# A change to a kernel

A Trainium2 kernel in raw Bass for eight cores. Each change is traced through the code before it is run; then its result is given, and at the end why.

## The inputs

From the reference program:

~~~python
D_MODEL = 1024
BATCH = 8
SEQ = 2048
DEPTH = 1
DEC_BATCH = 32
DEC_SEQ = 16
S5_GROUP = 16
S5_GROUPS = 32
S5_WIDTH = S5_GROUP * S5_GROUPS
S5_STATE = 64
LRU_WIDTH = D_MODEL
LRU_HEADS = 16
LRU_HEAD_DIM = LRU_WIDTH // LRU_HEADS
LRU_C = 8.0
CONV_W = 4
IN_COLS = 2 * S5_WIDTH + 2 * LRU_WIDTH + 2 * D_MODEL
EPS = 1e-6
DT_MIN = 1e-3
DT_MAX = 1e-1
def setup_inputs(seed: int = 0) -> dict:
    key = jax.random.key(seed)
    ks = jax.random.split(key, 32)
    f = jnp.float32
    nrm = lambda k, s, sc: sc * jax.random.normal(k, s, f)
    x_prompt = nrm(ks[0], (BATCH, SEQ, D_MODEL), 1.0)
    x_sample = nrm(ks[1], (DEC_BATCH, DEC_SEQ, D_MODEL), 1.0)
    state_s5 = nrm(ks[2], (DEPTH, DEC_BATCH, S5_GROUPS, S5_STATE, 2), 0.3)
    state_lru = nrm(ks[3], (DEPTH, DEC_BATCH, LRU_WIDTH), 0.5)
    state_conv = nrm(ks[4], (DEPTH, DEC_BATCH, CONV_W - 1, LRU_WIDTH), 1.0)
    ln_gain = 1.0 + nrm(ks[5], (DEPTH, D_MODEL), 0.05)
    w_in = nrm(ks[6], (DEPTH, D_MODEL, IN_COLS), D_MODEL ** -0.5)
    s5_lambda_re = -0.5 * jnp.exp(nrm(ks[7], (DEPTH, S5_GROUPS, S5_STATE), 0.05))
    s5_lambda_im = (math.pi * jnp.arange(S5_STATE, dtype=f)[None, None, :]
                    + nrm(ks[8], (DEPTH, S5_GROUPS, S5_STATE), 0.02))
    s5_log_dt = jax.random.uniform(ks[9], (DEPTH, S5_GROUPS), f,
                                   math.log(DT_MIN), math.log(DT_MAX))
    s5_b_re = nrm(ks[10], (DEPTH, S5_GROUPS, S5_STATE, S5_GROUP), (2.0 * S5_GROUP) ** -0.5)
    s5_b_im = nrm(ks[11], (DEPTH, S5_GROUPS, S5_STATE, S5_GROUP), (2.0 * S5_GROUP) ** -0.5)
    s5_c_re = nrm(ks[12], (DEPTH, S5_GROUPS, S5_GROUP, S5_STATE), S5_STATE ** -0.5)
    s5_c_im = nrm(ks[13], (DEPTH, S5_GROUPS, S5_GROUP, S5_STATE), S5_STATE ** -0.5)
    s5_d = nrm(ks[14], (DEPTH, S5_GROUPS, S5_GROUP), 1.0)
    w_glu = nrm(ks[15], (DEPTH, S5_WIDTH, S5_WIDTH), S5_WIDTH ** -0.5)
    b_glu = nrm(ks[16], (DEPTH, S5_WIDTH), 0.01)
    conv_w = nrm(ks[17], (DEPTH, CONV_W, LRU_WIDTH), CONV_W ** -0.5)
    conv_b = nrm(ks[18], (DEPTH, LRU_WIDTH), 0.01)
    lru_wa = nrm(ks[19], (DEPTH, LRU_HEADS, LRU_HEAD_DIM, LRU_HEAD_DIM), LRU_HEAD_DIM ** -0.5)
    lru_ba = nrm(ks[20], (DEPTH, LRU_HEADS, LRU_HEAD_DIM), 0.01)
    lru_wx = nrm(ks[21], (DEPTH, LRU_HEADS, LRU_HEAD_DIM, LRU_HEAD_DIM), LRU_HEAD_DIM ** -0.5)
    lru_bx = nrm(ks[22], (DEPTH, LRU_HEADS, LRU_HEAD_DIM), 0.01)
    a_c = jax.random.uniform(ks[23], (DEPTH, LRU_WIDTH), f, 0.9, 0.999)
    a_base = a_c ** (1.0 / LRU_C)
    lru_lambda = jnp.log(a_base) - jnp.log1p(-a_base)
    w_pa = nrm(ks[24], (DEPTH, S5_WIDTH, D_MODEL), S5_WIDTH ** -0.5)
    w_pb = nrm(ks[25], (DEPTH, LRU_WIDTH, D_MODEL), LRU_WIDTH ** -0.5)
    w_out = nrm(ks[26], (DEPTH, D_MODEL, D_MODEL), D_MODEL ** -0.5)
    final_gain = 1.0 + nrm(ks[27], (D_MODEL,), 0.05)
    return {'x_prompt': x_prompt, 'x_sample': x_sample, 'state_s5': state_s5,
            'state_lru': state_lru, 'state_conv': state_conv, 'ln_gain': ln_gain,
            'w_in': w_in, 's5_lambda_re': s5_lambda_re, 's5_lambda_im': s5_lambda_im,
            's5_log_dt': s5_log_dt, 's5_b_re': s5_b_re, 's5_b_im': s5_b_im,
            's5_c_re': s5_c_re, 's5_c_im': s5_c_im, 's5_d': s5_d, 'w_glu': w_glu,
            'b_glu': b_glu, 'conv_w': conv_w, 'conv_b': conv_b, 'lru_wa': lru_wa,
            'lru_ba': lru_ba, 'lru_wx': lru_wx, 'lru_bx': lru_bx, 'lru_lambda': lru_lambda,
            'w_pa': w_pa, 'w_pb': w_pb, 'w_out': w_out, 'final_gain': final_gain}
~~~

## The kernel

This version passes the check below. Parts that the changes do not touch are left out, as marked.

~~~python
import numpy as np
import concourse.bass as bass
import concourse.mybir as mybir
from concourse.bass_utils import run_bass_kernel_spmd
F32 = mybir.dt.float32
BF16 = mybir.dt.bfloat16
I32 = mybir.dt.int32
AF = mybir.ActivationFunctionType
ALU = mybir.AluOpType
NCORES = 8
D = 1024
NTOK = 2048 + 64
NT, HB, NU = 704, 352, 3
NC = NT // 8
NPC = 80
NBLK, NPAIR = 17, 9
RING, AHEAD = 8, 6
NXR = 12
PAD, GB = 4, 358
NG = 2 * NT + 2 * GB
NCP = NC
TWO_PI = float(2 * np.pi)
KZ, KC, K1, K8, NK = 0, 8, 8, 15, 16
FV_CW, FV_CB, FV_BA, FV_BX, FV_LAM, FV_BG, FV_LNG, NFV = 0, 32, 40, 48, 56, 64, 68, 76
class Arena:
    def __init__(self, ap, off=0):
        self.ap = ap
        self.off = off
    def take(self, shape, dt=F32):
        n = int(np.prod(shape[1:]))
        words = (n + 1) // 2 if dt == BF16 else n
        assert self.off + words <= self.ap.shape[1], (self.off, words, self.ap.shape)
        v = self.ap[:, self.off:self.off + words]
        self.off += words
        if dt != F32:
            v = v.bitcast(dt)
        if len(shape) == 3:
            v = v.rearrange("p (a b) -> p a b", b=shape[2])
        elif len(shape) == 4:
            v = v.rearrange("p (a b c) -> p a b c", b=shape[2], c=shape[3])
        return v
class Chain:
    def __init__(self, eng, sem):
        self.eng, self.sem, self.n, self.prior = eng, sem, 0, None
    def ready(self):
        if self.prior is not None:
            self.eng.wait_ge(*self.prior)
        return self.eng
    def put(self, ins, sem=None):
        if sem is None:
            self.n += 1
            ins.then_inc(self.sem, 1)
            self.prior = (self.sem, self.n)
        else:
            ins.then_inc(sem, 1)
            self.prior = (sem, 1)
def plan():
# ... lines 58 to 62 left out
    yield "ua", 2, 0
    yield "ua", 3, 0
    yield "shin", 0, 0
    yield "za", 0, 0
    yield "za", 1, 0
    yield "norm", 4, 1
    yield "za", 2, 0
    yield "za", 3, 0
    yield "norm", 5, 1
    for i in range(4):
        yield "ua", i, 1
    yield "shin", 0, 1
    yield "norm", 6, 2
    yield "norm", 7, 2
    for q in range(4):
        yield "bct", q, 0
    yield "kv", 0, 0
    yield "z", 0, 0
    for q in range(4):
        yield "toep", q, 0
    yield "norm", 8, 2
    for i in range(4):
        yield "za", i, 1
    yield "z", 1, 0
    for i in range(4):
        yield "ua", i, 2
    yield "shin", 0, 2
    yield "y", 0, 0
    for i in range(4):
        yield "za", i, 2
    yield "z", 0, 1
    yield "y", 1, 0
    yield "shout", 0, 0
    yield from zbs(0, 6)
    yield "z", 1, 1
    yield "y", 0, 1
    yield from zbs(6, 10)
    yield "glu", 0, 0
    yield "z", 0, 2
    yield "y", 1, 1
    yield "shout", 0, 1
    yield from zbs(10, 15)
    yield "z", 1, 2
    yield "y", 0, 2
    yield from zbs(15, 20)
    yield "glu", 0, 1
    yield "y", 1, 2
    yield "shout", 0, 2
    yield from zbs(20, 24)
    for j in range(9):
        if j < 8:
            yield "ub", j, 0
        if j > 0:
            yield "gate", j - 1, 2
            yield "exp", j - 1, 0
        if j < 8:
            yield "ub", j, 1
        if j > 0:
            yield "ga", j - 1, 0
            yield "sqrt", j - 1, 0
        if j == 1:
            yield "glu", 0, 2
        if j < 8:
            yield "gate", j, 0
            yield "ub", j, 2
            yield "cast", j, 1
        if j > 0:
            yield "ga", j - 1, 1
        if j < 8:
            yield "gate", j, 1
        yield "rec", j, 0
        if j > 0:
            yield "decay", j - 1, 0
            yield "ga", j - 1, 2
    for c in range(8):
        for u in range(NU):
            if (c, u) == (7, 2):
# ... lines 140 to 142 left out
    for b in range(4, NBLK):
        yield "out", b, 0
def zbs(a, b):
    for n in range(a, b):
        yield "zb", n // 3, n % 3
FRONT = ("norm", "ua", "za", "zb", "ub", "merge", "out")
COLS = {"ua": 0, "za": 4, "ub": 8, "zb": 16, "ga": 24, "gb": 32, "pa": 40, "pb": 48}
def tables():
    front, side, ring = {}, {}, []
    nf = ns = 0
    for stage, k, u in plan():
        if stage in FRONT:
# ... lines 155 to 165 left out
def build_program():
    nc = bass.Bass("TRN2", target_bir_lowering=False)
    def din(name, shape, dt=F32):
        return nc.dram_tensor(name, list(shape), dt, kind="ExternalInput").ap()
    def dout(name, shape, dt=F32):
        return nc.dram_tensor(name, list(shape), dt, kind="ExternalOutput").ap()
    def dmid(name, shape, dt):
        return nc.dram_tensor(name, list(shape), dt, kind="Internal").ap()
    def sb(name, shape, dt=F32):
        return nc.alloc_sbuf_tensor(name, list(shape), dt).ap()
    def sem(name):
        return nc.alloc_semaphore(name)
# ... lines 178 to 190 left out
    s5c_h = din("s5c_h", [128, 2, 16, 16])
    dmask_h = din("dmask_h", [128, 512])
    ident_h = din("ident_h", [128, 128])
    kvec_h = din("kvec_h", [128, NK])
    cvec_h = din("cvec_h", [128, NC])
    st_h_h = din("st_h_h", [128, 8, 5])
    st_halo_h = din("st_halo_h", [128, 8, 5, 3])
    st_s5_h = din("st_s5_h", [128, 2, 16, 5])
# ... lines 199 to 204 left out
    hT = sb("hT", [128, 8, PAD + NTOK], BF16)
    ybz_w = sb("ybz_w", [128, 8448])
    gz_w = sb("gz_w", [128, 4224])
# ... lines 208 to 211 left out
    ident = sb("ident", [128, 128])
    identp = sb("identp", [128, 240], BF16)
# ... lines 214 to 216 left out
    hst = sb("hst", [128, 8, 5])
    halo = sb("halo", [128, 8, 5, 3])
    s5st = sb("s5st", [128, 2, 16, 5])
    statA = sb("statA", [128, 4, 4])
    statB = sb("statB", [128, NXR, 4])
    small = sb("small", [128, 364])
    R = sb("R", [128, 24512])
    slot = [nc.alloc_psum_tensor(f"slot{i}", [128, 1024], F32).ap() for i in range(4)]
# ... lines 225 to 229 left out
    A = Arena(R)
    ua = [A.take([128, 8, 4, NC], BF16) for _ in range(NU)]
# ... lines 232 to 243 left out
    A = Arena(R, T_off)
# ... lines 245 to 247 left out
    A = Arena(R, T_off)
# ... lines 249 to 257 left out
    xt = [R[:, 2816 + 1024 * i:2816 + 1024 * i + 1024] for i in range(4)]
    ln = wab_w
    b2 = glu_w[:, 0:512].rearrange("p (r a b) -> p r a b", r=2, b=16)
    c2 = glu_w[:, 512:1024].rearrange("p (r a b) -> p r a b", r=2, b=16)
    A = Arena(ybz_w, 4224)
    xsb = [A.take([128, D], BF16) for _ in range(4)]
    TA, TB = (A.take([128, 8, 8, 16]) for _ in range(2))
    Kv = TA.rearrange("p a b c -> p (a b c)")[:, 0:256].bitcast(BF16)
    A = Arena(R[:, T_off:T_end])
# ... lines 267 to 269 left out
    dmask = A.take([128, 512])
    A = Arena(R[:, K_off:])
    KA, KG, MAG = (A.take([128, 16, NK]) for _ in range(3))
# ... lines 273 to 275 left out
    CHT = A.take([128, 16, NC])
    cNI, FRC, cHS = CS.bitcast(I32), CC, CC
    A = Arena(small)
    prm = A.take([128, 3, 16])
    kvec = A.take([128, NK])
    cvec = A.take([128, NC])
# ... lines 282 to 286 left out
    front, side, wl = tables()
    place = {key: n for n, key in enumerate(wl)}
    def bc_last(ap2, n):
        return ap2.unsqueeze(2).broadcast_to([128, ap2.shape[1], n])
    def bc_mid(ap2, n):
        return ap2.unsqueeze(1).broadcast_to([128, n, ap2.shape[1]])
    def grp(ap4, two, gi):
        return ap4[two * 64:two * 64 + 64, gi, :, :].rearrange("p a b -> p (a b)")
    def rows_of(b):
        return min(128, NTOK - 128 * b), 128 * b
    def fs(key):
        return slot[front[key] % 2]
    def ss(key):
        return slot[2 + side[key] % 2]
    def halves(ps):
        return ps.rearrange("p (b x) -> p b x", b=2)[:, :, 0:HB]
    def two(ap):
        return ap.rearrange("p (b x) -> p b x", b=2)
    def unit(ap, u):
        return ap[:, NT * u:NT * u + NT]
    def wide(u):
        return HB if u < 2 else GB
    def tap_in(key, u, w):
        return fs(key).rearrange("p (b x) -> p b x", b=2)[:, :, 1 + w:1 + w + wide(u)]
    def sample_v(key):
        return fs(key)[:, 798:874].rearrange("p (s l) -> p s l", l=19)
    def part(ap, u):
        return ap[:, NT * u:NT * u + 2 * wide(u)]
    def gaps(ap):
        return ap[:, 2048:NG].rearrange("p (s l) -> p s l", l=19)
    def gated(key, u):
        return ss(key).rearrange("p (b x) -> p b x", b=2)[:, :, 0:wide(u)]
    s_par, s_ln, s_small, s_mid = (sem(n) for n in ("par", "lnl", "smalls", "mid"))
    s_glw, s_wab = sem("glw"), sem("wab")
    s_vs, s_dt, s_ka, s_mag, s_fr, s_hs, s_ch, s_hs2, s_av, s_xv, s_r8 = (
        sem(n) for n in ("vs", "dt", "ka", "mag", "fr", "hs", "ch", "hs2", "avd", "xvd", "r8d"))
    s_pw, s_gz, s_bce, s_c2, s_nc, s_kv, s_te = (
        sem(n) for n in ("pw", "gz", "bce", "c2d", "ncd", "kvd", "te"))
    s_vset = sem("vset")
    s_xl = [sem(f"xl{i}") for i in range(4)]
    s_sq, s_sd, s_rcp, s_xb, s_hT, s_pad = (sem(n) for n in ("sq", "sd", "rcp", "xb", "hTd", "pad"))
    s_f, s_s = sem("f"), sem("s")
# ... lines 329 to 335 left out
        sem(n) for n in ("zd", "z1", "v", "spf", "spd", "ge", "gsgd", "gtmd", "yg"))
    s_ub, s_hp, s_cv, s_xcb, s_xcm, s_r, s_i, s_a2, s_a, s_q, s_g1, s_gg, s_gap, s_scan, s_yb, s_hst = (
        sem(n) for n in ("ubd", "hp", "cv", "xcbd", "xcmd", "r", "i", "a2d", "a", "q", "g1", "ggd", "gapd", "scan", "ybd", "hstd"))
# ... lines 339 to 342 left out
    fdone, sdone = [], []
    for stage, k, u in plan():
# ... lines 345 to 351 left out
        elif stage == "zb":
            fdone.append((s_zb, n + 1))
        elif stage == "ub":
            fdone.append((s_cv, 3 * n + 3))
        elif stage == "ga":
            sdone.append((s_ga, n + 1))
        elif stage == "merge":
# ... lines 359 to 376 left out
    def sp(e):
        def xrload(b):
            n, r0 = rows_of(b)
            e.dma_start(out=xr[b % NXR][0:n, :], in_=x_all[r0:r0 + n, :]).then_inc(s_xr[b % NXR], 16)
        def xload(b):
            n, r0 = rows_of(b)
            if b >= 4:
                e.wait_ge(s_xb, b - 3)
            e.dma_start(out=xt[b % 4][0:n, :], in_=x_all[r0:r0 + n, :]).then_inc(s_xl[b % 4], 16)
        xload(0)
        e.dma_start(out=ln, in_=ln_h).then_inc(s_ln, 16)
        xload(1)
        xload(2)
        xload(3)
        for stage, k, u in plan():
            if stage == "norm":
                for b in range(2 * k + 4, NBLK if k == 5 else 2 * k + 6):
                    if k <= 5:
                        xload(b)
            elif stage == "shin":
                e.wait_ge(s_ua, 4 * u + 4)
                e.dma_start(out=d_u[u], in_=ua[u].rearrange("p t i c -> p t (i c)")).then_inc(s_du[u], 16)
                e.wait_ge(s_du[u], 16)
                if u > 0:
                    e.wait_ge(s_xb, NBLK)
                for t in range(8):
                    e.dma_start(out=U8[u][16 * t:16 * t + 16].rearrange("p a i c -> p a (i c)"),
# ... lines 404 to 411 left out
            elif stage == "merge" and (k, u) == (0, 2):
# ... lines 413 to 415 left out
                    xrload(b)
                e.wait_ge(s_hst, 8)
                e.dma_start(out=o_h, in_=hst).then_inc(s_out, 16)
                e.wait_ge(s_ub, 24)
                e.dma_start(out=o_halo, in_=halo).then_inc(s_out, 16)
                e.wait_ge(s_sp, 6)
                e.dma_start(out=o_s5, in_=s5st).then_inc(s_out, 16)
            elif stage == "merge" and k in (5, 6, 7) and u == 0:
                e.wait_ge(s_ma, 3 * k)
                xrload(k)
            elif stage == "out":
                if k == 4:
                    e.wait_ge(s_s, side["merge", 7, 2, 0] + 1)
                    for b in range(8, 12):
                        xrload(b)
                n, r0 = rows_of(k)
                e.wait_ge(s_fin, k + 1)
                e.dma_start(out=y_all[r0:r0 + n, :], in_=xr[k % NXR][0:n, :]).then_inc(s_yst[k % NXR], 16)
                if 4 <= k < 9:
                    e.wait_ge(s_yst[k - 4], 16)
                    xrload(k + 8)
        e.wait_ge(s_out, 48)
        for i in range(NXR):
            e.wait_ge(s_yst[i], 16 * len(range(i, NBLK, NXR)))
    def pe(e):
        def bank_ab(key):
            f = front[key]
            if f >= 2:
                e.wait_ge(*fdone[f - 2])
            return fs(key)
        def bank_cd(key):
            s = side[key]
            if s >= 2:
                e.wait_ge(*sdone[s - 2])
            return ss(key)
        def chunk(name, k, u):
            n = place[name, k]
            if u == 0:
                e.wait_ge(s_wd[n % RING], 16 * (n // RING + 1))
            return ring[n % RING].rearrange("p (a b) -> p a b", b=128)
        def win(name, k, u, out):
            w = chunk(name, k, u)
            t0 = PAD + NT * u
            for h in range(2):
                for kk in range(8):
                    m = e.matmul(out[:, 512 * h:512 * h + HB], lhsT=w[:, kk, :], rhs=hT[:, kk, t0:t0 + HB], start=kk == 0, stop=kk == 7)
                t0 += HB
            return m
        e.wait_ge(s_vset, 1)
        for stage, k, u in plan():
            key = (stage, k, u)
            n3 = 3 * k + u
            if stage == "norm":
                psv = bank_ab(key).bitcast(BF16).rearrange("p (b k t) -> p b k t", b=2, t=128)
                for b in range(2 * k, min(2 * k + 2, NBLK)):
                    n, _ = rows_of(b)
                    e.wait_ge(s_xb, b + 1)
                    for kk in range(8):
                        m = e.transpose(out=psv[:, b % 2, kk, 0:n], in_=xsb[b % 4][0:n, kk * 128:(kk + 1) * 128], identity=identp[0:n, 0:n])
                m.then_inc(s_f, 1)
            elif stage in ("ua", "za", "zb"):
                if stage == "ua" and k == 0:
                    e.wait_ge(s_hT, 3 * u + 3)
                win(stage, k, u, bank_ab(key)).then_inc(s_f, 1)
            elif stage == "ga":
                win(stage, k, u, bank_cd((stage, k, u, 0))).then_inc(s_s, 1)
            elif stage == "ub":
                if n3 == 0:
                    e.wait_ge(s_pad, 1)
                w = chunk(stage, k, u)
                out = bank_ab(key)
# ... lines 487 to 491 left out
                if u == 2:
                    for kk in range(8):
                        m = e.matmul(sample_v(key)[:, :, 3:19], lhsT=w[:, kk, :], rhs=hT[:, kk, PAD + 2048:PAD + NTOK].rearrange("p (s l) -> p s l", l=16), start=kk == 0, stop=kk == 7)
                m.then_inc(s_f, 1)
            elif stage == "bct":
                psv = bank_cd((stage, k, u, 0)).rearrange("p (g r x) -> p g r x", g=4, r=2)
                e.wait_ge(s_gz, k // 2 + 1)
                for gi in range(4):
                    for r in range(2):
                        m = e.transpose(out=psv[:, gi, r, :], in_=Gz[r][:, 4 * k + gi, :, :].rearrange("p a b -> p (a b)"), identity=ident)
                m.then_inc(s_s, 1)
# ... lines 503 to 599 left out
            elif stage == "out":
                n, r0 = rows_of(k)
                out = bank_ab(key)
                if k == 0:
                    e.wait_ge(s_wo, 128)
                e.wait_ge(s_mT, 22 + (r0 + n - 1) // NT)
                for h in range(2):
                    for kk in range(8):
                        m = e.matmul(out[0:n, 512 * h:512 * h + 512], lhsT=mT[:, kk, r0:r0 + n], rhs=w_out[:, kk, 512 * h:512 * h + 512], start=kk == 0, stop=kk == 7)
                m.then_inc(s_f, 1)
    def act(e):
        e.dma_start(out=prm, in_=s5prm_h).then_inc(s_par, 16)
        e.dma_start(out=kvec, in_=kvec_h).then_inc(s_par, 16)
        e.dma_start(out=fvec, in_=fvec_h).then_inc(s_small, 16)
        e.dma_start(out=b2, in_=s5b_h).then_inc(s_small, 16)
        e.dma_start(out=ident, in_=ident_h).then_inc(s_small, 16)
        e.dma_start(out=cvec, in_=cvec_h).then_inc(s_mid, 16)
        e.dma_start(out=c2, in_=s5c_h).then_inc(s_mid, 16)
        e.dma_start(out=dmask, in_=dmask_h).then_inc(s_mid, 16)
        e.dma_start(out=hst, in_=st_h_h).then_inc(s_mid, 16)
        e.dma_start(out=halo, in_=st_halo_h).then_inc(s_mid, 16)
        e.dma_start(out=s5st, in_=st_s5_h).then_inc(s_mid, 16)
        e.wait_ge(s_par, 32)
        e.activation(out=dt_, in_=logdt, func=AF.Exp).then_inc(s_dt, 1)
        e.wait_ge(s_ka, 1)
        e.activation(out=MAG, in_=KA, func=AF.Exp).then_inc(s_mag, 1)
        e.wait_ge(s_fr, 1)
        e.activation(out=PS_, in_=FRK, func=AF.Sin, scale=TWO_PI).then_inc(s_hs, 1)
        e.activation(out=pHS, in_=FRK, func=AF.Sin, scale=TWO_PI / 2).then_inc(s_hs, 1)
        def squares(k):
            for b in range(2 * k, min(2 * k + 2, NBLK)):
                m, _ = rows_of(b)
                st = statA[0:m, b % 4, :]
                e.wait_ge(s_xl[b % 4], 16 * (b // 4 + 1))
                if b >= 4:
                    e.wait_ge(s_f, front["norm", b // 2 - 2, (b // 2 - 2) // 3] + 1)
                    e.wait_ge(s_xb, b - 3)
                e.activation(out=xsb[b % 4][0:m, :], in_=xt[b % 4][0:m, :], func=AF.Square, accum_out=st[:, 0:1]).then_inc(s_sq, 1)
                e.wait_ge(s_sq, b + 1)
                e.activation(out=st[:, 1:2], in_=st[:, 0:1], func=AF.Sqrt, bias=1e-6, scale=1.0 / D).then_inc(s_sd, 1)
        squares(0)
        for stage, k, u in plan():
            key = (stage, k, u)
            n = 3 * k + u
            if stage in ("ua", "za", "zb", "ub", "merge"):
                e.wait_ge(s_f, front[key] + 1)
            if stage == "norm":
                if k + 1 < NPAIR:
                    squares(k + 1)
                if k == 4:
                    e.wait_ge(s_ch, 1)
                    e.activation(out=CS, in_=FRC, func=AF.Sin, scale=TWO_PI).then_inc(s_hs2, 1)
                    e.wait_ge(s_hs2, 1)
                    e.activation(out=cHS, in_=FRC, func=AF.Sin, scale=TWO_PI / 2).then_inc(s_hs2, 1)
                    e.wait_ge(s_hs2, 2)
                    e.activation(out=cHS, in_=cHS, func=AF.Square).then_inc(s_hs2, 1)
                    e.wait_ge(s_hs2, 3)
                    e.activation(out=CC, in_=cHS, func=AF.Identity, scale=-2.0, bias=1.0).then_inc(s_hs2, 1)
                    e.wait_ge(s_r8, 1)
                    e.copy(out=R8T[:, :, 1:NC], in_=bc_last(R8, NC - 1)).then_inc(s_hs2, 1)
                    e.wait_ge(s_mid, 96)
                    e.activation(out=ncim, in_=c2[:, 1, :, :], func=AF.Identity, scale=-1.0).then_inc(s_nc, 1)
                e.wait_ge(s_f, front[key] + 1)
                r0 = PAD + 256 * k
                psv = fs(key).bitcast(BF16).rearrange("p (b k t) -> p b k t", b=2, t=128)
                if k < NPAIR - 1:
                    e.copy(out=hT[:, :, r0:r0 + 256].rearrange("p k (b t) -> p b k t", b=2), in_=psv).then_inc(s_hT, 1)
                else:
                    e.copy(out=hT[:, :, r0:r0 + 64], in_=psv[:, 0, :, 0:64]).then_inc(s_hT, 1)
            elif stage == "ua":
                if u == 2:
                    e.wait_ge(s_xb, NBLK)
                e.copy(out=ua[u][:, :, k, :].rearrange("p t (b c) -> p b t c", b=2),
                       in_=halves(fs(key)).rearrange("p b (c t) -> p b t c", t=8)).then_inc(s_ua, 1)
            elif stage == "za":
                e.activation(out=unit(sza[:, k, :], u).rearrange("p (t b c) -> p b t c", t=8, b=2),
                             in_=halves(fs(key)).rearrange("p b (c t) -> p b t c", t=8), func=AF.Silu).then_inc(s_za, 1)
            elif stage == "zb":
                if n == 12:
                    e.wait_ge(s_s, side["toep", 3, 0, 0] + 1)
                e.activation(out=two(unit(szb[:, k, :], u)), in_=halves(fs(key)), func=AF.Silu).then_inc(s_zb, 1)
            elif stage == "kv":
                e.wait_ge(s_av, 1)
                e.activation(out=xv, in_=av, func=AF.Exp, scale=-1.0).then_inc(s_xv, 1)
            elif stage == "bct":
                e.wait_ge(s_s, side[stage, k, u, 0] + 1)
                e.copy(out=BcT[:, 4 * k:4 * k + 4, :, :].rearrange("p a r x -> p (a r x)"), in_=ss((stage, k, u, 0))).then_inc(s_bce, 1)
            elif stage == "toep":
                e.wait_ge(s_s, side[stage, k, u, 0] + 1)
                for h in range(2):
                    t = 2 * k + h
                    e.copy(out=Toep[:, :, 16 * t:16 * t + 16], in_=ss((stage, k, u, 0))[:, 512 * h:512 * h + 512].rearrange("p (g x) -> p g x", x=16)).then_inc(s_te, 1)
            elif stage == "y":
                for q in range(2):
                    e.wait_ge(s_s, side[stage, k, u, q] + 1)
                    psv = ss((stage, k, u, q)).rearrange("p (b x) -> p b x", b=2)[:, :, 0:HB].rearrange("p b (g c) -> p b g c", g=4)
                    e.activation(out=U8[u][:, :, 2 * k + q, :].rearrange("p (g w) c -> p w g c", w=2), in_=psv, func=AF.Gelu_apprx_tanh).then_inc(s_ge, 1)
            elif stage == "glu":
                for q in range(4):
                    e.wait_ge(s_s, side[stage, k, u, q] + 1)
                    g = halves(ss((stage, k, u, q)))
                    e.activation(out=g, in_=g, func=AF.Tanh, bias=hv[:, 24 + q:25 + q], scale=0.5).then_inc(s_gsg, 1)
            elif stage == "ub":
                s = k % 2
                if n == 0:
                    e.wait_ge(s_sp, 6)
                    e.wait_ge(s_s, side["y", 1, 2, 1] + 1)
                if u == 0 and k >= 2:
                    e.wait_ge(s_g1, k - 1)
                if u == 2:
                    e.copy(out=sample_v(key)[:, :, 0:3], in_=halo[:, k, 1:5, :]).then_inc(s_hp, 1)
                    e.wait_ge(s_hp, k + 1)
                m = e.activation(out=part(xc[s], u).rearrange("p (b x) -> p b x", b=2), in_=tap_in(key, u, 3), func=AF.Identity,
                                 scale=fvec[:, FV_CW + 4 * k + 3:FV_CW + 4 * k + 4], bias=fvec[:, FV_CB + k:FV_CB + k + 1])
                if u == 2:
                    e.copy(out=halo[:, k, 0, :], in_=fs(key)[:, 795:798])
                    m = e.copy(out=halo[:, k, 1:5, :], in_=sample_v(key)[:, :, 16:19])
                m.then_inc(s_ub, 1)
            elif stage == "gate":
                s = k % 2
                if u == 0 and k >= 2:
                    e.wait_ge(s_yb, k - 1)
                    e.wait_ge(s_hst, k - 1)
                e.wait_ge(s_s, side[stage, k, u, 0] + 1)
                e.activation(out=part(rb[s], u).rearrange("p (b x) -> p b x", b=2), in_=gated((stage, k, u, 0), u), func=AF.Tanh, bias=hv[:, k:k + 1], scale=0.5).then_inc(s_r, 1)
                e.wait_ge(s_s, side[stage, k, u, 1] + 1)
                e.activation(out=part(ig[s], u).rearrange("p (b x) -> p b x", b=2), in_=gated((stage, k, u, 1), u), func=AF.Tanh, bias=hv[:, 8 + k:9 + k], scale=0.5).then_inc(s_i, 1)
            elif stage == "cast":
                if n >= 2:
                    e.wait_ge(s_s, side["gate", (n - 2) // 3, (n - 2) % 3, 1] + 1)
                e.wait_ge(s_cv, 3 * n + 3)
                e.copy(out=xcb[n % 2][:, 0:NT], in_=part(xc[k % 2], u)).then_inc(s_xcm, 1)
            elif stage == "exp":
                e.wait_ge(s_r, 3 * k + 3)
                if k >= 1:
                    e.wait_ge(s_gg, k)
                e.activation(out=a2, in_=rb[k % 2], func=AF.Exp, scale=clam[:, k:k + 1], bias=clam[:, k:k + 1]).then_inc(s_a2, 1)
            elif stage == "sqrt":
                e.wait_ge(s_a2, k + 1)
                e.activation(out=a2, in_=a2, func=AF.Sqrt, bias=0.25, scale=-0.25).then_inc(s_q, 1)
            elif stage == "decay":
                e.wait_ge(s_a2, k + 1)
# ... lines 742 to 758 left out
            elif stage == "out":
# ... lines 760 to 762 left out
                if k == 0:
                    e.wait_ge(s_s, side["merge", 7, 1, 1] + 1)
                else:
                    e.wait_ge(s_sqB, k)
                e.activation(out=junkB[0:m, :], in_=xr[k % NXR][0:m, :], func=AF.Square, accum_out=st[:, 0:1]).then_inc(s_sqB, 1)
                e.wait_ge(s_sqB, k + 1)
                e.activation(out=st[:, 1:2], in_=st[:, 0:1], func=AF.Sqrt, bias=1e-6, scale=1.0 / D).then_inc(s_sdB, 1)
    def dve(e):
        c = Chain(e, s_vs)
        def tt(out, a, b, op, to=None):
            c.put(c.ready().tensor_tensor(out=out, in0=a, in1=b, op=op), to)
        def ts(out, a, s1, op0, s2=None, op1=None):
            if op1 is None:
                c.put(c.ready().tensor_scalar(out=out, in0=a, scalar1=s1, scalar2=None, op0=op0))
            else:
                c.put(c.ready().tensor_scalar(out=out, in0=a, scalar1=s1, scalar2=s2, op0=op0, op1=op1))
        def cp(out, a):
            c.put(c.ready().tensor_copy(out=out, in_=a))
        def norm(b):
            n, _ = rows_of(b)
            st = statA[0:n, b % 4, :]
            if b == 0:
                e.wait_ge(s_ln, 16)
            e.wait_ge(s_sd, b + 1)
            e.reciprocal(out=st[:, 2:3], in_=st[:, 1:2]).then_inc(s_rcp, 1)
            e.wait_ge(s_rcp, b + 1)
            e.scalar_tensor_tensor(out=xsb[b % 4][0:n, :], in0=xt[b % 4][0:n, :], scalar=st[:, 2:3], in1=ln[0:n, :], op0=ALU.mult, op1=ALU.mult).then_inc(s_xb, 1)
        def family(half, k0, Xre, Xim):
            G = slice(8 * half, 8 * half + 8)
            def pw(p):
                return p[:, G, k0:k0 + 8].unsqueeze(3).broadcast_to([128, 8, 8, 16])
            def bb(x):
                return x[:, G, :].unsqueeze(2).broadcast_to([128, 8, 8, 16])
            tt(TA, pw(PWre), bb(Xre), ALU.mult)
            tt(TB, pw(PWim), bb(Xim), ALU.mult)
            yield G
            tt(TA, pw(PWre), bb(Xim), ALU.mult)
            tt(TB, pw(PWim), bb(Xre), ALU.mult)
            yield G
        flat = lambda ap: ap.rearrange("p a b c -> p a (b c)")
        e.memset(hT[:, :, 0:PAD], 0.0).then_inc(s_pad, 1)
        e.memset(identp[:, 128:240], 0.0).then_inc(s_pad, 1)
        e.memset(R8T[:, :, 0:1], 0.0).then_inc(s_pad, 1)
        e.wait_ge(s_dt, 1)
        tt(are, lam_re, dt_, ALU.mult)
        tt(angt, lam_im, dt_, ALU.mult)
        ts(angt, angt, 1.0 / TWO_PI, ALU.mult)
        tt(KA, bc_last(are, NK), bc_mid(kvec, 16), ALU.mult, to=s_ka)
        tt(KG, bc_last(angt, NK), bc_mid(kvec, 16), ALU.mult)
        cp(pNI, KG)
        cp(pNF, pNI)
        tt(FRK, KG, pNF, ALU.subtract, to=s_fr)
        e.wait_ge(s_small, 48)
        c.put(c.ready().tensor_copy(out=identp[:, 0:128], in_=ident), s_vset)
        cp(FRK8, FRK[:, :, K8])
        tt(nr, lam_re, lam_re, ALU.mult)
        tt(t2, lam_im, lam_im, ALU.mult)
        tt(den, nr, t2, ALU.add)
        c.put(c.ready().reciprocal(out=den, in_=den))
        norm(0)
        e.wait_ge(s_mag, 1)
        c.put(c.ready().tensor_copy(out=R8, in_=MAG[:, :, K8]), s_r8)
# ... lines 825 to 839 left out
        tt(t1, t1, t2, ALU.subtract)
        tt(cim, t1, den, ALU.mult)
        norm(3)
        bre, bim = b2[:, 0, :, :], b2[:, 1, :, :]
        tt(Bre, bc_last(cre, 16), bre, ALU.mult)
        tt(tb, bc_last(cim, 16), bim, ALU.mult)
        tt(Bre, Bre, tb, ALU.subtract)
# ... lines 847 to 850 left out
        norm(5)
        e.wait_ge(s_mid, 96)
        tt(CHT, bc_last(FRK8, NC), bc_mid(cvec, 16), ALU.mult)
        norm(6)
# ... lines 855 to 889 left out
        c.put(c.ready().reciprocal(out=zv, in_=zv))
# ... lines 891 to 898 left out
        c.put(c.ready().scalar_tensor_tensor(out=pv, in0=pv, scalar=2.0, in1=yv, op0=ALU.mult, op1=ALU.add))
# ... lines 900 to 906 left out
        for stage, k, u in plan():
# ... lines 908 to 912 left out
            if stage == "z":
                v = 2 * u + k
                G = slice(8 * k, 8 * k + 8)
# ... lines 916 to 986 left out
            elif stage == "rec":
# ... lines 988 to 990 left out
                def tap(v, w):
                    if not new:
                        return
                    if w == 0:
                        e.wait_ge(s_ub, 3 * k + v + 1)
                    else:
                        e.wait_ge(s_cv, 9 * k + 3 * v + w)
                    o = part(xc[sn], v).rearrange("p (b x) -> p b x", b=2)
                    e.scalar_tensor_tensor(out=o, in0=tap_in(("ub", k, v), v, w), scalar=cw[w], in1=o, op0=ALU.mult, op1=ALU.add).then_inc(s_cv, 1)
                def cast(v):
                    if not new:
                        return
                    m = 3 * k + v
                    if m >= 2:
                        e.wait_ge(s_s, side["gate", (m - 2) // 3, (m - 2) % 3, 1] + 1)
                    e.wait_ge(s_cv, 3 * m + 3)
                    e.tensor_copy(out=xcb[m % 2][:, 0:2 * wide(v)], in_=part(xc[sn], v)).then_inc(s_xcb, 1)
                tap(0, 0)
# ... lines 1009 to 1030 left out
                if old:
# ... lines 1032 to 1037 left out
                    Y = szb[:, j, 2048:NTOK].rearrange("p (s l) -> p s l", l=16)
# ... lines 1039 to 1059 left out
            elif stage == "out":
                m, _ = rows_of(k)
                st = statB[0:m, k % NXR, :]
                X = xr[k % NXR][0:m, :]
# ... lines 1064 to 1070 left out
                e.wait_ge(s_rcB, k + 1)
                e.scalar_tensor_tensor(out=X, in0=X, scalar=st[:, 2:3], in1=fg[0:m, :], op0=ALU.mult, op1=ALU.mult).then_inc(s_fin, 1)
    def pool(e):
        src = {"ua": 0, "za": 4, "ub": 8, "zb": 16, "ga": 24, "gb": 32}
        def load(n):
            name, k = wl[n]
            if n >= RING:
                was, kw = wl[n - RING]
                if was in ("pa", "pb"):
                    e.wait_ge(s_s, side["merge", kw, 2, 0 if was == "pa" else 1] + 1)
                else:
                    if was == "ga":
                        e.wait_ge(s_s, side[was, kw, 2, 0] + 1)
                    else:
                        e.wait_ge(s_f, front["merge" if was == "gb" else was, kw, 2] + 1)
            if name == "pa":
                e.dma_start(out=ring[n % RING][:, 0:512], in_=w_pa_h[k]).then_inc(s_wd[n % RING], 16)
            elif name == "pb":
                e.dma_start(out=ring[n % RING], in_=w_pb_h[k]).then_inc(s_wd[n % RING], 16)
            else:
                e.dma_start(out=ring[n % RING], in_=w_in_h[src[name] + k]).then_inc(s_wd[n % RING], 16)
        for n in range(4):
            load(n)
        e.wait_ge(s_xb, 4)
        for n in range(4, RING):
            load(n)
        for stage, k, u in plan():
# ... lines 1098 to 1107 left out
            if stage == "z" and u == 1 and k == 0:
                e.wait_ge(s_c2, 4)
                e.wait_ge(s_kv, 2)
                e.dma_start(out=w_glu, in_=w_glu_h).then_inc(s_glw, 16)
                e.wait_ge(s_xb, NBLK)
                e.dma_start(out=wa_bd, in_=wa_h).then_inc(s_wab, 16)
                e.dma_start(out=wx_bd, in_=wx_h).then_inc(s_wab, 16)
# ... lines 1115 to 1130 left out
_CACHE = {}
def _host_layout(inp, core):
    f = np.float32
    g = lambda k: np.asarray(inp[k], dtype=f)
    b0 = 4 * core
    d = {}
    d["x_all"] = np.ascontiguousarray(np.concatenate([g("x_prompt")[core], g("x_sample")[b0:b0 + 4].reshape(64, D)], axis=0))
    return d
# ... lines 1139 to 1170 left out
    def gp_layout(a):
        sh = a.shape[2:]
        a = a.reshape(16, 2, 64, *sh)
        perm = (1, 2, 0) + tuple(range(3, 3 + len(sh)))
        return np.ascontiguousarray(a.transpose(*perm).reshape(128, 16, *sh))
# ... lines 1176 to 1208 left out
def kernel(**inputs):
# ... lines 1210 to 1220 left out
    R = res.results
# ... lines 1222 to 1224 left out
    def s5_out(o, idx):
        a = o[:, :, :, idx].reshape(2, 64, 2, 16, len(idx))
        return a.transpose(4, 3, 0, 1, 2).reshape(len(idx), 32, 64, 2)
    def h_out(o, idx):
        return o[:, :, idx].transpose(2, 1, 0).reshape(len(idx), D)
    def c_out(o, idx):
        return o[:, :, idx, :].transpose(2, 3, 1, 0).reshape(len(idx), 3, D)
# ... lines 1232 to 1240 left out
~~~

## The check

Each version is built for the chip and then run in the instruction-level simulator with its race detector on. The run must end, and the outputs must be finite and agree with the reference within bounds. A version can fail by a data race, a semaphore race, a deadlock, NaN or inf, wrong values, a read of memory that it has not written, or a refusal by the build. The simulator fills memory that was never written with NaN and refuses most reads of bytes that still belong to an earlier tile. The race detector takes semaphore waits and drains, with what follows from them, as order. Queue order serves between TensorE's matmuls and transposes, except in the row-tile case below; on another engine it does not order a compute instruction's write after an earlier compute instruction's read, whatever the distance. It also counts as data races, when nothing orders them, two engines on one PSUM bank and 32-partition quadrant, reads included; two matmuls from different row tiles of one tiling mode into one bank and quadrant; and two Pool instructions in which different Q7 cores both read or both write the same 16 partitions, the cores being counted from each operand's start partition. A wait on an engine's compute instruction covers its earlier compute instructions. Most reads of SBUF or PSUM bytes last written under another tensor's name are refused, padding included.

## Change 1, to the kernel above

~~~diff
--- before.py
+++ after.py
@@ -63,77 +63,84 @@
     yield "ua", 2, 0
     yield "ua", 3, 0
     yield "shin", 0, 0
-    yield "za", 0, 0
-    yield "za", 1, 0
     yield "norm", 4, 1
-    yield "za", 2, 0
-    yield "za", 3, 0
     yield "norm", 5, 1
-    for i in range(4):
-        yield "ua", i, 1
+    yield "ua", 0, 1
+    yield "ua", 1, 1
+    yield "norm", 6, 2
+    yield "ua", 2, 1
+    yield "ua", 3, 1
     yield "shin", 0, 1
-    yield "norm", 6, 2
     yield "norm", 7, 2
+    yield "norm", 8, 2
     for q in range(4):
         yield "bct", q, 0
     yield "kv", 0, 0
     yield "z", 0, 0
-    for q in range(4):
-        yield "toep", q, 0
-    yield "norm", 8, 2
-    for i in range(4):
-        yield "za", i, 1
-    yield "z", 1, 0
     for i in range(4):
         yield "ua", i, 2
     yield "shin", 0, 2
+    for q in range(4):
+        yield "toep", q, 0
+    yield "za", 0, 0
+    yield "z", 1, 0
+    for i in (1, 2, 3):
+        yield "za", i, 0
     yield "y", 0, 0
+    yield "z", 0, 1
+    for i in range(4):
+        yield "za", i, 1
+    yield "y", 1, 0
+    yield "shout", 0, 0
+    yield "z", 1, 1
     for i in range(4):
         yield "za", i, 2
-    yield "z", 0, 1
-    yield "y", 1, 0
-    yield "shout", 0, 0
-    yield from zbs(0, 6)
-    yield "z", 1, 1
     yield "y", 0, 1
-    yield from zbs(6, 10)
+    yield "z", 0, 2
+    yield from zbs(0, 3)
     yield "glu", 0, 0
-    yield "z", 0, 2
+    yield from zbs(3, 5)
     yield "y", 1, 1
     yield "shout", 0, 1
-    yield from zbs(10, 15)
     yield "z", 1, 2
+    yield from zbs(5, 9)
     yield "y", 0, 2
-    yield from zbs(15, 20)
+    yield from zbs(9, 12)
     yield "glu", 0, 1
+    yield "ub", 0, 0
     yield "y", 1, 2
     yield "shout", 0, 2
-    yield from zbs(20, 24)
-    for j in range(9):
+    yield from zbs(12, 14)
+    yield "ub", 0, 1
+    yield from zbs(14, 17)
+    yield "gate", 0, 0
+    yield "ub", 0, 2
+    yield "cast", 0, 1
+    yield from zbs(17, 21)
+    yield "gate", 0, 1
+    yield "rec", 0, 0
+    yield from zbs(21, 24)
+    for j in range(1, 9):
         if j < 8:
             yield "ub", j, 0
-        if j > 0:
-            yield "gate", j - 1, 2
-            yield "exp", j - 1, 0
+        yield "gate", j - 1, 2
+        yield "exp", j - 1, 0
         if j < 8:
             yield "ub", j, 1
-        if j > 0:
-            yield "ga", j - 1, 0
-            yield "sqrt", j - 1, 0
+        yield "ga", j - 1, 0
+        yield "sqrt", j - 1, 0
         if j == 1:
             yield "glu", 0, 2
         if j < 8:
+            yield "ub", j, 2
             yield "gate", j, 0
-            yield "ub", j, 2
             yield "cast", j, 1
-        if j > 0:
-            yield "ga", j - 1, 1
+        yield "ga", j - 1, 1
         if j < 8:
             yield "gate", j, 1
         yield "rec", j, 0
-        if j > 0:
-            yield "decay", j - 1, 0
-            yield "ga", j - 1, 2
+        yield "decay", j - 1, 0
+        yield "ga", j - 1, 2
     for c in range(8):
         for u in range(NU):
             if (c, u) == (7, 2):
@@ -259,8 +266,10 @@
     ln = wab_w
     b2 = glu_w[:, 0:512].rearrange("p (r a b) -> p r a b", r=2, b=16)
     c2 = glu_w[:, 512:1024].rearrange("p (r a b) -> p r a b", r=2, b=16)
+    A = Arena(gz_w)
+    xsb = [A.take([128, D], BF16) for _ in range(8)]
     A = Arena(ybz_w, 4224)
-    xsb = [A.take([128, D], BF16) for _ in range(4)]
+    junk = [A.take([128, D], BF16) for _ in range(2)]
     TA, TB = (A.take([128, 8, 8, 16]) for _ in range(2))
     Kv = TA.rearrange("p a b c -> p (a b c)")[:, 0:256].bitcast(BF16)
     A = Arena(R[:, T_off:T_end])
@@ -322,7 +331,8 @@
         sem(n) for n in ("vs", "dt", "ka", "mag", "fr", "hs", "ch", "hs2", "avd", "xvd", "r8d"))
     s_pw, s_gz, s_bce, s_c2, s_nc, s_kv, s_te = (
         sem(n) for n in ("pw", "gz", "bce", "c2d", "ncd", "kvd", "te"))
-    s_vset = sem("vset")
+    s_id = sem("idl")
+    s_ho = sem("ho")
     s_xl = [sem(f"xl{i}") for i in range(4)]
     s_sq, s_sd, s_rcp, s_xb, s_hT, s_pad = (sem(n) for n in ("sq", "sd", "rcp", "xb", "hTd", "pad"))
     s_f, s_s = sem("f"), sem("s")
@@ -352,7 +362,7 @@
         elif stage == "zb":
             fdone.append((s_zb, n + 1))
         elif stage == "ub":
-            fdone.append((s_cv, 3 * n + 3))
+            fdone.append((s_cv, 3 * n + 3, k + 1 if u == 2 else 0))
         elif stage == "ga":
             sdone.append((s_ga, n + 1))
         elif stage == "merge":
@@ -384,16 +394,12 @@
                 e.wait_ge(s_xb, b - 3)
             e.dma_start(out=xt[b % 4][0:n, :], in_=x_all[r0:r0 + n, :]).then_inc(s_xl[b % 4], 16)
         xload(0)
+        xload(1)
         e.dma_start(out=ln, in_=ln_h).then_inc(s_ln, 16)
-        xload(1)
-        xload(2)
-        xload(3)
+        for b in range(2, NBLK):
+            xload(b)
         for stage, k, u in plan():
-            if stage == "norm":
-                for b in range(2 * k + 4, NBLK if k == 5 else 2 * k + 6):
-                    if k <= 5:
-                        xload(b)
-            elif stage == "shin":
+            if stage == "shin":
                 e.wait_ge(s_ua, 4 * u + 4)
                 e.dma_start(out=d_u[u], in_=ua[u].rearrange("p t i c -> p t (i c)")).then_inc(s_du[u], 16)
                 e.wait_ge(s_du[u], 16)
@@ -416,7 +422,7 @@
                     xrload(b)
                 e.wait_ge(s_hst, 8)
                 e.dma_start(out=o_h, in_=hst).then_inc(s_out, 16)
-                e.wait_ge(s_ub, 24)
+                e.wait_ge(s_ho, 8)
                 e.dma_start(out=o_halo, in_=halo).then_inc(s_out, 16)
                 e.wait_ge(s_sp, 6)
                 e.dma_start(out=o_s5, in_=s5st).then_inc(s_out, 16)
@@ -441,7 +447,9 @@
         def bank_ab(key):
             f = front[key]
             if f >= 2:
-                e.wait_ge(*fdone[f - 2])
+                e.wait_ge(*fdone[f - 2][0:2])
+                if len(fdone[f - 2]) > 2 and fdone[f - 2][2]:
+                    e.wait_ge(s_ho, fdone[f - 2][2])
             return fs(key)
         def bank_cd(key):
             s = side[key]
@@ -461,7 +469,8 @@
                     m = e.matmul(out[:, 512 * h:512 * h + HB], lhsT=w[:, kk, :], rhs=hT[:, kk, t0:t0 + HB], start=kk == 0, stop=kk == 7)
                 t0 += HB
             return m
-        e.wait_ge(s_vset, 1)
+        e.wait_ge(s_id, 16)
+        e.wait_ge(s_pad, 3)
         for stage, k, u in plan():
             key = (stage, k, u)
             n3 = 3 * k + u
@@ -471,7 +480,7 @@
                     n, _ = rows_of(b)
                     e.wait_ge(s_xb, b + 1)
                     for kk in range(8):
-                        m = e.transpose(out=psv[:, b % 2, kk, 0:n], in_=xsb[b % 4][0:n, kk * 128:(kk + 1) * 128], identity=identp[0:n, 0:n])
+                        m = e.transpose(out=psv[:, b % 2, kk, 0:n], in_=xsb[b % 8][0:n, kk * 128:(kk + 1) * 128], identity=identp[0:n, 0:n])
                 m.then_inc(s_f, 1)
             elif stage in ("ua", "za", "zb"):
                 if stage == "ua" and k == 0:
@@ -496,6 +505,7 @@
             elif stage == "bct":
                 psv = bank_cd((stage, k, u, 0)).rearrange("p (g r x) -> p g r x", g=4, r=2)
                 e.wait_ge(s_gz, k // 2 + 1)
+                e.wait_ge(s_mid, 96)
                 for gi in range(4):
                     for r in range(2):
                         m = e.transpose(out=psv[:, gi, r, :], in_=Gz[r][:, 4 * k + gi, :, :].rearrange("p a b -> p (a b)"), identity=ident)
@@ -612,41 +622,47 @@
         e.dma_start(out=kvec, in_=kvec_h).then_inc(s_par, 16)
         e.dma_start(out=fvec, in_=fvec_h).then_inc(s_small, 16)
         e.dma_start(out=b2, in_=s5b_h).then_inc(s_small, 16)
-        e.dma_start(out=ident, in_=ident_h).then_inc(s_small, 16)
-        e.dma_start(out=cvec, in_=cvec_h).then_inc(s_mid, 16)
-        e.dma_start(out=c2, in_=s5c_h).then_inc(s_mid, 16)
-        e.dma_start(out=dmask, in_=dmask_h).then_inc(s_mid, 16)
-        e.dma_start(out=hst, in_=st_h_h).then_inc(s_mid, 16)
-        e.dma_start(out=halo, in_=st_halo_h).then_inc(s_mid, 16)
-        e.dma_start(out=s5st, in_=st_s5_h).then_inc(s_mid, 16)
+        e.dma_start(out=c2, in_=s5c_h).then_inc(s_small, 16)
+        def squares(p):
+            for b in range(2 * p, min(2 * p + 2, NBLK)):
+                m, _ = rows_of(b)
+                e.wait_ge(s_xl[b % 4], 16 * (b // 4 + 1))
+                if b >= 2:
+                    e.wait_ge(s_sq, b - 1)
+                e.activation(out=junk[b % 2][0:m, :], in_=xt[b % 4][0:m, :], func=AF.Square, accum_out=statA[0:m, b % 4, 0:1]).then_inc(s_sq, 1)
+        def roots(p):
+            m, _ = rows_of(2 * p)
+            st = statA[0:m, 2 * p % 4:2 * p % 4 + min(2, NBLK - 2 * p), :]
+            e.wait_ge(s_sq, min(2 * p + 2, NBLK))
+            e.activation(out=st[:, :, 1], in_=st[:, :, 0], func=AF.Sqrt, bias=1e-6, scale=1.0 / D).then_inc(s_sd, 1)
         e.wait_ge(s_par, 32)
         e.activation(out=dt_, in_=logdt, func=AF.Exp).then_inc(s_dt, 1)
         e.wait_ge(s_ka, 1)
         e.activation(out=MAG, in_=KA, func=AF.Exp).then_inc(s_mag, 1)
+        squares(0)
         e.wait_ge(s_fr, 1)
         e.activation(out=PS_, in_=FRK, func=AF.Sin, scale=TWO_PI).then_inc(s_hs, 1)
         e.activation(out=pHS, in_=FRK, func=AF.Sin, scale=TWO_PI / 2).then_inc(s_hs, 1)
-        def squares(k):
-            for b in range(2 * k, min(2 * k + 2, NBLK)):
-                m, _ = rows_of(b)
-                st = statA[0:m, b % 4, :]
-                e.wait_ge(s_xl[b % 4], 16 * (b // 4 + 1))
-                if b >= 4:
-                    e.wait_ge(s_f, front["norm", b // 2 - 2, (b // 2 - 2) // 3] + 1)
-                    e.wait_ge(s_xb, b - 3)
-                e.activation(out=xsb[b % 4][0:m, :], in_=xt[b % 4][0:m, :], func=AF.Square, accum_out=st[:, 0:1]).then_inc(s_sq, 1)
-                e.wait_ge(s_sq, b + 1)
-                e.activation(out=st[:, 1:2], in_=st[:, 0:1], func=AF.Sqrt, bias=1e-6, scale=1.0 / D).then_inc(s_sd, 1)
-        squares(0)
+        roots(0)
+        squares(1)
+        roots(1)
         for stage, k, u in plan():
             key = (stage, k, u)
             n = 3 * k + u
             if stage in ("ua", "za", "zb", "ub", "merge"):
                 e.wait_ge(s_f, front[key] + 1)
             if stage == "norm":
-                if k + 1 < NPAIR:
-                    squares(k + 1)
-                if k == 4:
+                e.wait_ge(s_f, front[key] + 1)
+                r0 = PAD + 256 * k
+                psv = fs(key).bitcast(BF16).rearrange("p (b k t) -> p b k t", b=2, t=128)
+                if k < NPAIR - 1:
+                    e.copy(out=hT[:, :, r0:r0 + 256].rearrange("p k (b t) -> p b k t", b=2), in_=psv).then_inc(s_hT, 1)
+                else:
+                    e.copy(out=hT[:, :, r0:r0 + 64], in_=psv[:, 0, :, 0:64]).then_inc(s_hT, 1)
+                if k + 2 < NPAIR:
+                    squares(k + 2)
+                    roots(k + 2)
+                if k == 8:
                     e.wait_ge(s_ch, 1)
                     e.activation(out=CS, in_=FRC, func=AF.Sin, scale=TWO_PI).then_inc(s_hs2, 1)
                     e.wait_ge(s_hs2, 1)
@@ -658,14 +674,8 @@
                     e.wait_ge(s_r8, 1)
                     e.copy(out=R8T[:, :, 1:NC], in_=bc_last(R8, NC - 1)).then_inc(s_hs2, 1)
                     e.wait_ge(s_mid, 96)
+                    e.wait_ge(s_small, 48)
                     e.activation(out=ncim, in_=c2[:, 1, :, :], func=AF.Identity, scale=-1.0).then_inc(s_nc, 1)
-                e.wait_ge(s_f, front[key] + 1)
-                r0 = PAD + 256 * k
-                psv = fs(key).bitcast(BF16).rearrange("p (b k t) -> p b k t", b=2, t=128)
-                if k < NPAIR - 1:
-                    e.copy(out=hT[:, :, r0:r0 + 256].rearrange("p k (b t) -> p b k t", b=2), in_=psv).then_inc(s_hT, 1)
-                else:
-                    e.copy(out=hT[:, :, r0:r0 + 64], in_=psv[:, 0, :, 0:64]).then_inc(s_hT, 1)
             elif stage == "ua":
                 if u == 2:
                     e.wait_ge(s_xb, NBLK)
@@ -703,7 +713,6 @@
                 s = k % 2
                 if n == 0:
                     e.wait_ge(s_sp, 6)
-                    e.wait_ge(s_s, side["y", 1, 2, 1] + 1)
                 if u == 0 and k >= 2:
                     e.wait_ge(s_g1, k - 1)
                 if u == 2:
@@ -711,12 +720,14 @@
                     e.wait_ge(s_hp, k + 1)
                 m = e.activation(out=part(xc[s], u).rearrange("p (b x) -> p b x", b=2), in_=tap_in(key, u, 3), func=AF.Identity,
                                  scale=fvec[:, FV_CW + 4 * k + 3:FV_CW + 4 * k + 4], bias=fvec[:, FV_CB + k:FV_CB + k + 1])
+                m.then_inc(s_ub, 1)
                 if u == 2:
                     e.copy(out=halo[:, k, 0, :], in_=fs(key)[:, 795:798])
-                    m = e.copy(out=halo[:, k, 1:5, :], in_=sample_v(key)[:, :, 16:19])
-                m.then_inc(s_ub, 1)
+                    e.copy(out=halo[:, k, 1:5, :], in_=sample_v(key)[:, :, 16:19]).then_inc(s_ho, 1)
             elif stage == "gate":
                 s = k % 2
+                if n == 0:
+                    e.wait_ge(s_s, side["y", 1, 2, 1] + 1)
                 if u == 0 and k >= 2:
                     e.wait_ge(s_yb, k - 1)
                     e.wait_ge(s_hst, k - 1)
@@ -780,13 +791,17 @@
             c.put(c.ready().tensor_copy(out=out, in_=a))
         def norm(b):
             n, _ = rows_of(b)
-            st = statA[0:n, b % 4, :]
+            p = b // 2
             if b == 0:
                 e.wait_ge(s_ln, 16)
-            e.wait_ge(s_sd, b + 1)
-            e.reciprocal(out=st[:, 2:3], in_=st[:, 1:2]).then_inc(s_rcp, 1)
-            e.wait_ge(s_rcp, b + 1)
-            e.scalar_tensor_tensor(out=xsb[b % 4][0:n, :], in0=xt[b % 4][0:n, :], scalar=st[:, 2:3], in1=ln[0:n, :], op0=ALU.mult, op1=ALU.mult).then_inc(s_xb, 1)
+            if b % 2 == 0:
+                pair = statA[0:n, b % 4:b % 4 + min(2, NBLK - b), :]
+                e.wait_ge(s_sd, p + 1)
+                e.reciprocal(out=pair[:, :, 2], in_=pair[:, :, 1]).then_inc(s_rcp, 1)
+                e.wait_ge(s_rcp, p + 1)
+            if b >= 8:
+                e.wait_ge(s_f, front["norm", p - 4, (p - 4) // 3] + 1)
+            e.scalar_tensor_tensor(out=xsb[b % 8][0:n, :], in0=xt[b % 4][0:n, :], scalar=statA[0:n, b % 4, 2:3], in1=ln[0:n, :], op0=ALU.mult, op1=ALU.mult).then_inc(s_xb, 1)
         def family(half, k0, Xre, Xim):
             G = slice(8 * half, 8 * half + 8)
             def pw(p):
@@ -812,8 +827,6 @@
         cp(pNI, KG)
         cp(pNF, pNI)
         tt(FRK, KG, pNF, ALU.subtract, to=s_fr)
-        e.wait_ge(s_small, 48)
-        c.put(c.ready().tensor_copy(out=identp[:, 0:128], in_=ident), s_vset)
         cp(FRK8, FRK[:, :, K8])
         tt(nr, lam_re, lam_re, ALU.mult)
         tt(t2, lam_im, lam_im, ALU.mult)
@@ -840,6 +853,7 @@
         tt(t1, t1, t2, ALU.subtract)
         tt(cim, t1, den, ALU.mult)
         norm(3)
+        e.wait_ge(s_small, 48)
         bre, bim = b2[:, 0, :, :], b2[:, 1, :, :]
         tt(Bre, bc_last(cre, 16), bre, ALU.mult)
         tt(tb, bc_last(cim, 16), bim, ALU.mult)
@@ -1001,6 +1015,8 @@
                     if not new:
                         return
                     m = 3 * k + v
+                    if m == 0:
+                        e.wait_ge(s_s, side["y", 1, 2, 1] + 1)
                     if m >= 2:
                         e.wait_ge(s_s, side["gate", (m - 2) // 3, (m - 2) % 3, 1] + 1)
                     e.wait_ge(s_cv, 3 * m + 3)
@@ -1089,9 +1105,16 @@
                 e.dma_start(out=ring[n % RING], in_=w_pb_h[k]).then_inc(s_wd[n % RING], 16)
             else:
                 e.dma_start(out=ring[n % RING], in_=w_in_h[src[name] + k]).then_inc(s_wd[n % RING], 16)
+        e.dma_start(out=identp[:, 0:128], in_=ident_h).then_inc(s_id, 16)
         for n in range(4):
             load(n)
-        e.wait_ge(s_xb, 4)
+        e.dma_start(out=ident, in_=ident_h).then_inc(s_mid, 16)
+        e.dma_start(out=cvec, in_=cvec_h).then_inc(s_mid, 16)
+        e.dma_start(out=dmask, in_=dmask_h).then_inc(s_mid, 16)
+        e.dma_start(out=hst, in_=st_h_h).then_inc(s_mid, 16)
+        e.dma_start(out=halo, in_=st_halo_h).then_inc(s_mid, 16)
+        e.dma_start(out=s5st, in_=st_s5_h).then_inc(s_mid, 16)
+        e.wait_ge(s_xb, 10)
         for n in range(4, RING):
             load(n)
         for stage, k, u in plan():
~~~

### Trace

1. Hunks in order.
 - `plan`: `za` moves behind `norm 8`; `ub 0`, `gate 0` and `rec 0` interleave with the `zb` stages.
 - `xsb`: eight slots in `gz_w`; new `junk` (two slots) at `ybz_w` word 4224, so `TA`/`TB` shift.
 - Semaphores: `s_vset` becomes `s_id`, and `s_ho` is added.
 - `fdone` for `ub` gains a third element, used in `bank_ab`.
 - `sp`: all `xload` calls are issued up front; the `o_halo` store waits `s_ho` 8.
 - `pe`: opening waits on `s_id` and `s_pad`; `xsb[b % 8]`; `bct` waits `s_mid` 96.
 - `act`: DMAs reshuffled; `squares`/`roots` per pair; the table work moves to `norm 8`.
 - `act` `ub`: `s_ub` moves to the activation, `s_ho` sits on the last halo copy, and the `y 1 2` wait moves to `gate`.
 - `dve`: paired reciprocal, `s_small` wait moved, `cast` waits for `y 1 2`.
 - `pool`: casting load of `identp`, six constant DMAs, `s_xb` 10.

2. Space. `xsb` takes 8 × 512 = 4096 words of the 4224 in `gz_w`. `junk` is 1024 words, then `TA` and `TB` at 1024 each: 4224 + 3072 = 7296, below 8448. Both fit.

3. Who else uses `gz_w`? The allocation lines for `sza` are left out, but 4 × 2112 bf16 is 4224 words, so an alias with `sza` is plausible. The first `za` now follows `norm 8`, and ScalarE waits `s_f` at `front[key] + 1`, which covers PE's earlier transposes; those in turn waited `s_xb` 17. Under that layout the alias is ordered.

4. Statistics, pair 2 (blocks 4 and 5, slots 0 and 1). `squares(2)` waits `s_xl[0]` 32; that load was issued after `s_xb` 1, hence after `norm(0)` finished, which waited `s_sd` 1. The overwrite of `statA` column 0 is therefore after the root of pair 0 read it. Block 5 is covered likewise by `s_xb` 2. The DVE reciprocal waits `s_sd` 3, `roots(2)` waits `s_sq` 6, and this carries `s_xb` 1 and 2, so column 2 is free. For the last pair, p = 8: one block, `statA[0:64, 0:1]`, `s_sq` ≥ 17. The counts agree.

5. `junk[b % 2]`: at b = 2 the wait is `s_sq` 1, so block 0's write has landed; at b = 16 it is 15, so block 14's has. Closed. `xsb[b % 8]`: at b = 8, DVE waits `front["norm", 0, 0] + 1`; at b = 16, `front["norm", 4, 1] + 1`, and `norm 4` is yielded with u = 1. Closed.

6. Could the start deadlock? ScalarE runs `roots(0)` and `roots(1)` before the plan loop, giving `s_sd` 2, enough for `norm(0)` to `norm(3)`. `norm(5)` needs `s_sd` 3, from `roots(2)` in stage `norm 0`, after PE's `norm 0`, which needs `s_xb` 2, `s_id` 16 and `s_pad` 3. The three `s_pad` memsets lead the DVE stream. `s_mid` 96 is six pool DMAs issued before the `s_xb` 10 wait; `s_small` 48 is `fvec`, `b2`, `c2`. `norm(9)` needs only PE's `norm 0`. No cycle there.

7. The `identp` load casts fp32 to bf16. The Trainium skill's DMA page restricts casts to the GpSimd queue, and this is issued from pool. It writes columns 0:128 and the memset columns 128:240, so they are disjoint.

8. Interleaving `ub 0`. PE's front order runs `ub 0 0`, `zb` 12, `zb` 13, `ub 0 1`. `zb` 13 waits `s_cv` 3 from the taps in `rec 0`. DVE's `tap(0, 0)` needs `s_ub` 1, whose ScalarE producer needs `s_sp` 6 and PE's `ub 0 0`. `cast(0)` needs `y 1 2`, which PE issues before `zb` 12. `gate 0 0` follows `zb` 16 and precedes `ub 0 2`; nothing printed closes a ring.

9. Is `xc` free when `ub 0 0` is written ahead of `y 1 2`? The placement of `xc` is in left-out lines; the verdict cannot rest on it.

10. The halo hunk. The old code ended with `m = e.copy(out=halo[:, k, 1:5, :], ...)` and then `m.then_inc(s_ub, 1)`, so for u = 2 the `s_ub` increment came after every ScalarE read of the front slot. The new code puts `m.then_inc(s_ub, 1)` directly behind the activation, and afterwards issues `e.copy(out=halo[:, k, 0, :], in_=fs(key)[:, 795:798])` and `e.copy(out=halo[:, k, 1:5, :], in_=sample_v(key)[:, :, 16:19]).then_inc(s_ho, 1)`.

11. Which banks do these reads touch? A slot is 1024 fp32, two banks of 512. Columns 795:798 are in the second bank. `sample_v` is columns 798:874, also the second bank. All 128 partitions take part.

12. What does DVE do once `s_ub` arrives? For k = 0, v = 2, w = 0, `tap` runs `e.wait_ge(s_ub, 3 * k + v + 1)`, which is 3, and that is met by the activation of `ub 0 2`. It then issues `scalar_tensor_tensor` with `in0=tap_in(("ub", k, v), v, w)`. With w = 0 and `wide(2)` = 358, `tap_in` reads columns 1:359 of each half, so 513:871 of the slot: the second bank, on every partition.

13. Does anything order that read with the two halo copies? `s_ho` is waited on in only two places, by `sp` (value 8) and by PE in `bank_ab` (value k + 1); no DVE hunk adds it. The `s_ub` wait covers ScalarE work up to the activation, not the copies queued behind it. The copies wait for nothing from DVE. Taps w = 1 and 2 wait only `s_cv`, so they inherit the gap.

14. Could a left-out wait in `rec` close it? Lines 1009 to 1030 are left out, and the diff adds nothing in them. It would have to wait on ScalarE work queued after the copies; the next such work is `cast 0 1` and `gate 0 1`. `tap` itself, printed in full, carries only the two waits quoted. The pattern also repeats for k = 1 to 7.

15. Is a pair of reads harmless? The Trainium skill's PSUM page counts ScalarE and VectorE on one bank and quadrant as a collision, reads against reads included, with wrong data for the readers. The check states the same. Different columns do not help.

16. The remaining uses of `s_ho` are sound: PE refills the slot only after `s_cv` and `s_ho`, and the `o_halo` store waits for all eight copies.

17. Weighing. The buffer moves, paired statistics and startup semaphores hold on the printed lines; the `xc` placement stays open. The firm fault is the early `s_ub` increment, which leaves ScalarE's halo reads unordered with DVE's first tap on the second bank, first at `ub 0 2`. The forecast is a data race of the PSUM bank kind.

Verdict before the run: it fails with a data race (chance of passing: 6 in 100).

### Result

The version failed with a data race.

~~~text
PsumBankConflict: PSUM bank conflict (core 0): DVE READ(slot0) and the earlier Activation READ(slot0) both use PSUM bank 1, partitions 0-31, and nothing orders them: the earlier instruction is Activation instruction #132 and engine DVE is only synchronized with Activation instructions through #130.
Prior Instruction I-4697 : ACT TensorCopy out=[dt.float32@halo_set+3:[[120, 128], [1, 12]]] in=[dt.float32@slot0_set+814:[[1024, 128], [19, 4], [1, 3]]]  update:S[ho]++1
Current Instruction I-5711 : DVE TensorScalarPtr out=[dt.float32@R_set+9856:[[24512, 128], [1, 716]]] in=[dt.float32@slot0_set+1:[[1024, 128], [512, 2], [1, 358]], dt.float32@fvec_set:[[76, 128], [1, 1]], dt.float32@R_set+9856:[[24512, 128], [1, 716]]] op0=AluOpType.mult reverse0=False op1=AluOpType.add reverse1=False apply_transpose=False is_tensor_scalar_addr=False is_scalar_tensor_tensor=True is_tensor_tensor_scan=False negate_second_output=False  update:S[cv]++1
~~~

## Trying a fix

Step 10 to step 14 already found this fault. Activation #132, with `update:S[ho]++1`, is the second halo copy of `ub 0 2`; DVE knows only #130, the activation carrying `s_ub`. The repair must make `tap(2, 0)` wait for `s_ho` at `k + 1`, for every k; `s_ub` keeps its early place.

~~~diff
--- before.py
+++ after.py
@@ -1008,4 +1008,6 @@
                     if w == 0:
                         e.wait_ge(s_ub, 3 * k + v + 1)
+                        if v == 2:
+                            e.wait_ge(s_ho, k + 1)
                     else:
                         e.wait_ge(s_cv, 9 * k + 3 * v + w)
~~~

Each k adds one to `s_ho`, on the second copy, and a wait on it covers the first copy too. Taps 1 and 2 follow through `s_cv`. The copies wait for nothing from DVE after their `s_f` and `s_hp` waits, so no ring forms. No space changes. The risk left is a later fault in the reordered `ub`, `gate` and `rec` stages; that weighs little. Chance of passing: 86 in 100.

The patched version passed the check.

The run confirms that the `s_ho` wait in `tap` orders DVE behind both halo copies; it was not run on a chip. The patch cures the fault. It gives up the overlap of the first tap of u = 2 with those copies, so no printed wait gains from the early `s_ub` any more. Putting that increment back on the last halo copy is another place to mend.

## Why change 1 failed

The deciding rule is that two engines on one PSUM bank and 32-partition quadrant need an order, reads against reads included. It stands in the check and on the Trainium skill's PSUM page, which measured ScalarE and VectorE reads colliding, with mostly wrong data for the readers; a chip meets the fault whenever the accesses overlap in time. Before the change, `s_ub` rose at the last halo copy for u = 2, so the wait in `tap` covered both copies.

The trace in hindsight. The forecast before the change's run was right, by the reported cause. Steps 10 to 13 decided it. Step 6 is false where it says that `norm(9)` needs only PE's `norm 0`: it also uses the reciprocal that `norm(8)` makes after `s_sd` 5, which comes from `roots(4)`, and ScalarE issues that in stage `norm 2` after PE's `norm 2`. The patched version keeps these waits and passes, so the conclusion that there is no cycle stands. Step 14 leaves out `zb` 17 to 20, which ScalarE runs between `cast 0 1` and `gate 0 1`. The result settles that step's doubt: no left-out wait in `rec` covers the copies. Steps 3 and 9 rested on left-out allocation lines (`sza`, `xc`); the patched version keeps those placements and passes, which clears them for the simulator only. Step 8 closed on printed lines alone, and the patched version keeps that plan order too.

To carry over. When a semaphore increment is moved to an earlier instruction on its engine, list every later instruction it used to cover. For each waiter that nothing else orders behind them, check what follows the wait against the bytes they read and write, and against their PSUM banks and quadrants, reads included.
